# A change to a kernel

A Trainium2 kernel in raw Bass. Each change is traced through the code before it is run; then its result is given, and at the end why.

## The inputs

From the reference program:

~~~python
D_MODEL = 1024
BATCH = 1
SEQ = 1024
DEPTH = 1
DEC_BATCH = 1
DEC_SEQ = 32
PAST_LEN = 1024
CHUNK = 64
N_META = 16
HEAD_DIM = 64
FOX_HEADS = 8
SB_HEADS = 8
FOX_WIDTH = FOX_HEADS * HEAD_DIM
SB_WIDTH = SB_HEADS * HEAD_DIM
Q_BLOCK = 128
NORM_EPS = 1e-6
MASK_VALUE = -1e30
PEER_HEADS = 8
PEER_N_KEYS = 128
PEER_N_EXPERTS = PEER_N_KEYS * PEER_N_KEYS
PEER_DK = 256
PEER_HALF = PEER_DK // 2
PEER_TOPK = 16
PEER_BLOCK = 256
IN_SIZES = (FOX_WIDTH, FOX_WIDTH, FOX_WIDTH, FOX_HEADS, SB_WIDTH, SB_WIDTH, SB_WIDTH, D_MODEL, D_MODEL)
IN_WIDTH = sum(IN_SIZES)
SPLIT_POINTS = tuple(int(s) for s in np.cumsum(IN_SIZES)[:-1])
kernel_name = "gated_fox_stickbreak_peer_stream_step"
_drawn_inputs = setup_inputs
def setup_inputs(seed: int = 0) -> dict:
    key = jax.random.key(seed)
    ks = jax.random.split(key, 24)
    nrm = lambda k, shape, s=1.0: jax.random.normal(k, shape, jnp.float32) * s
    cache_len = N_META + PAST_LEN
    return {
        "x_prompt": nrm(ks[0], (BATCH, SEQ, D_MODEL)),
        "x_sample": nrm(ks[1], (DEC_BATCH, DEC_SEQ, D_MODEL)),
        "cache_fox_k": nrm(ks[2], (DEPTH, DEC_BATCH, cache_len, FOX_HEADS, HEAD_DIM)),
        "cache_fox_v": nrm(ks[3], (DEPTH, DEC_BATCH, cache_len, FOX_HEADS, HEAD_DIM)),
        "cache_fox_logf": jax.nn.log_sigmoid(2.0 + nrm(ks[4], (DEPTH, DEC_BATCH, cache_len, FOX_HEADS), 0.5)),
        "cache_sb_k": nrm(ks[5], (DEPTH, DEC_BATCH, cache_len, SB_HEADS, HEAD_DIM)),
        "cache_sb_v": nrm(ks[6], (DEPTH, DEC_BATCH, cache_len, SB_HEADS, HEAD_DIM)),
        "meta_tokens": nrm(ks[7], (N_META, D_MODEL)),
        "norm_mix": 1.0 + nrm(ks[8], (DEPTH, D_MODEL), 0.02),
        "w_in": nrm(ks[9], (DEPTH, D_MODEL, IN_WIDTH), D_MODEL ** -0.5),
        "b_forget": 2.0 + nrm(ks[10], (DEPTH, FOX_HEADS), 0.1),
        "fox_q_norm": 1.0 + nrm(ks[11], (DEPTH, HEAD_DIM), 0.02),
        "fox_k_norm": 1.0 + nrm(ks[12], (DEPTH, HEAD_DIM), 0.02),
        "w_o_fox": nrm(ks[13], (DEPTH, FOX_WIDTH, D_MODEL), FOX_WIDTH ** -0.5),
        "w_o_sb": nrm(ks[14], (DEPTH, SB_WIDTH, D_MODEL), SB_WIDTH ** -0.5),
        "w_out": nrm(ks[15], (DEPTH, D_MODEL, D_MODEL), D_MODEL ** -0.5),
        "norm_ffn": 1.0 + nrm(ks[16], (DEPTH, D_MODEL), 0.02),
        "w_peer_q": nrm(ks[17], (DEPTH, D_MODEL, PEER_HEADS * PEER_DK), D_MODEL ** -0.5),
        "peer_sub_keys_1": nrm(ks[18], (DEPTH, PEER_N_KEYS, PEER_HALF), PEER_HALF ** -0.5),
        "peer_sub_keys_2": nrm(ks[19], (DEPTH, PEER_N_KEYS, PEER_HALF), PEER_HALF ** -0.5),
        "expert_u": nrm(ks[20], (DEPTH, PEER_N_EXPERTS, D_MODEL), D_MODEL ** -0.5),
        "expert_v": nrm(ks[21], (DEPTH, PEER_N_EXPERTS, D_MODEL), PEER_HEADS ** -0.5),
    }
def setup_inputs(seed=0):
    import zlib
    import numpy as np
    out = dict(_drawn_inputs(seed))
    spreads = {}
    factors = {'cache_fox_logf': 74.27,
     'norm_mix': 2.693,
     'fox_q_norm': 5.33,
     'fox_k_norm': 3.129,
     'norm_ffn': 4.852}
    for name, (base, spread) in spreads.items():
        noise = np.random.default_rng([zlib.crc32(name.encode()), seed]).standard_normal(out[name].shape)
        drawn = base * np.exp(spread * noise) if base else spread * noise
        out[name] = __import__('jax').numpy.asarray(drawn.astype(out[name].dtype))
    for name, factor in factors.items():
        out[name] = (out[name] * factor).astype(out[name].dtype)
    return out
~~~

## The kernel

This version passes the check below. Parts that the changes do not touch are left out, as marked.

~~~python
from contextlib import ExitStack
import concourse.bass as bass
from concourse import mybir
F32 = mybir.dt.float32
F32R = mybir.dt.float32r
BF16 = mybir.dt.bfloat16
U32 = mybir.dt.uint32
ALU = mybir.AluOpType
ACT = mybir.ActivationFunctionType
AX = mybir.AxisListType
P = 128
D = 1024
KD = D // P
HEADS = 8
DH = 64
WID = HEADS * DH
META = 16
NP = META + 1024
NS = 32
PAST = META + 1024
KS = PAST + NS
T = NP + NS
TILES = -(-T // P)
LAST = T - (TILES - 1) * P
SAMPLES = TILES - 1
# ... lines 26 to 28 left out
BANK = 512
START = 1
NK = 128
TOPK = 16
PAIRS = HEADS // 2
PW = 2 * DH
LOT = 4
# ... lines 36 to 42 stand in the diff
ARENA = 22640
def rows_of(t):
    return P if t != SAMPLES else LAST
def first_row(t):
    return t * P
def query_rows(t):
    return P if t != SAMPLES else NS
# ... lines 50 to 63 left out
    def __init__(self, eng, sem, base=0):
        self.eng, self.sem, self.base, self.n = eng, sem, base, 0
    def __call__(self, ins):
        self.n += 1
        ins.then_inc(self.sem, 1)
        self.eng.wait_ge(self.sem, self.base + self.n)
QK = (0, 1, 3, 4)
# ... lines 71 to 81 stand in the diff
    def __init__(self):
        self.staged, self.normed, self.turned = {}, {}, {}
# ... lines 84 to 90 stand in the diff
                    staged += 1
                    self.staged[g, c, ti] = staged
                    slot = self.slot(c, ti)
                    if c in (1, 2, 4, 5):
                        slots[slot] += 16 * len(row_parts(t))
                    if c >= 6:
                        slots[slot] += 16
# ... lines 98 to 101 left out
                    if c in QK:
                        banks[turned % NT] += 16 * len(positions(t))
                        self.t_stored[turned] = banks[turned % NT]
                        self.turned[g, c, ti] = turned
                        turned += 1
            self.all_staged.append(staged)
            self.all_turned.append(turned)
            self.all_normed.append(normed)
# ... lines 110 to 116 stand in the diff
    if t != SAMPLES:
        return [(j, META + j * P, P) for j in range(t + 1)] + [(8, 0, META)]
    return [(j, META + j * P, P) for j in range(8)] + [(8, 0, META), (9, PAST, NS)]
def turn_groups(t):
    blocks = key_blocks(t)
    return [blocks[i:i + 4] for i in range(0, len(blocks), 4)]
class Plan:
    def __init__(self):
# ... lines 125 to 160 left out
        self.pair_loaded, total = [], [0, 0]
        for i, (g, sub, hp) in enumerate(self.pairs):
            total[i % 2] += 16 * (12 if sub[0] == SAMPLES else 8)
            self.pair_loaded.append(total[i % 2])
# ... lines 165 to 171 stand in the diff
            count = self.tiles[g][0] * LOTS - first - (0 if NEW[g] else LEFT)
            total, done = sum(w for _, _, w in steps), 0
            for step, kind, w in steps:
                a = first + int(done * count / total + 1e-6)
# ... lines 176 to 186 left out
def merge_steps(tiles):
    steps = [("outputs",), ("y", 0), ("y", 1), ("merged",), ("h", 0), ("h", 1), ("norm",), ("turned",)]
# ... lines 189 to 196 left out
ALL_SLOTS = (TILES - 1) * NK + NK // 4
# ... lines 198 to 201 left out
def stream(nc, io, dram, keep, consts):
    plan = Plan()
    proj = Projections()
    cq = keep["cq"]
    ident, ident_b, masks, iota16 = consts["ident"], consts["ident_b"], consts["masks"], consts["iota16"]
    slots = ALL_SLOTS
    dve_slots = [sum(plan.on_dve(i) for i in range(k)) for k in range(slots + 1)]
    pe_slots = [k - n for k, n in enumerate(dve_slots)]
    with ExitStack() as ctx:
        sb = lambda n, s, d=F32: ctx.enter_context(nc.sbuf_tensor(n, s, d))
        sem = lambda n: ctx.enter_context(nc.semaphore(n))
# ... lines 213 to 229 left out
        g_mix = sb("g_mix", [P, KD])
# ... lines 231 to 236 left out
        def carve(*shape):
            n = 1
            for x in shape:
                n *= x
            at[0] += n
            assert at[0] <= ARENA, at[0]
            flat = arena[:, at[0] - n:at[0]]
            if len(shape) == 1:
                return flat
            names = "abcd"[:len(shape)]
            return flat.rearrange(f"p ({' '.join(names)}) -> p {' '.join(names)}", **{x: y for x, y in zip(names[1:], shape[1:])})
# ... lines 248 to 263 left out
        ot = carve(KD, 2 * P)
        merged_at = at[0]
        mt = carve(KD, 2 * P)
        xh = [carve(D) for _ in range(2)]
        project_end = at[0]
        g_row = carve(D)
        qh = [carve(2, 2 * P) for _ in range(2)]
        rest = [carve(4, NK) for _ in range(2)]
        top = [carve(2, HEADS, TOPK) for _ in range(2)]
        idx = [carve(2, HEADS, TOPK).bitcast(U32) for _ in range(2)]
        idf = carve(2, HEADS, TOPK)
        sc, ex, ci = carve(HEADS, TOPK), carve(HEADS, TOPK), carve(HEADS, TOPK).bitcast(U32)
        cab, caf = carve(2, HEADS, TOPK).bitcast(U32), carve(2, HEADS, TOPK)
# ... lines 277 to 290 stand in the diff
        ct = carve(1 + META + 2 * P)[0:HEADS]
        at[0] = project_end
        tst = [carve(BANK) for _ in range(2)]
# ... lines 294 to 302 stand in the diff
        rest2 = mt
        pv = ctx.enter_context(nc.psum_tensor("pv", [P, D], F32))
        pb = ctx.enter_context(nc.psum_tensor("pb", [P, 6, BANK], F32))
        po = pb[:, 5, 0:DH]
        pt, pf = pb[:, 4, :], pb[:, 5, :]
# ... lines 308 to 319 stand in the diff
        logf_ready, lt_ready, lt_out = sem("logf_ready"), sem("lt_ready"), sem("lt_out")
        c_ready, cq_ready, cq_out = sem("c_ready"), sem("cq_ready"), sem("cq_out")
        sk_in = sem("sk_in")
# ... lines 323 to 330 left out
        gates_in = [sem(f"gates_in{i}") for i in range(2)]
        x_in = [sem(f"x_in_m{i}") for i in range(2)]
# ... lines 333 to 359 left out
        def slot_index(k):
            t, j = tile_of(k), k - tile_of(k) * NK
            return rows_u[:, t % 4, j:j + 1] if t != SAMPLES else rows_pk[:, j:j + 1]
        def lot_gates(b):
            t, j = tile_of(b * LOT), b * LOT - tile_of(b * LOT) * NK
            return gw[:, t % 4, j:j + LOT] if t != SAMPLES else gw_pk[:, j:j + LOT]
        def wave_heads(g):
            return g * HEADS
        def banks_before(g):
# ... lines 369 to 378 stand in the diff
            g, c = divmod(n, 2 * COLS + CHUNKS)
            used = g * (COLS + 4)
            if not NEW[g]:
                c += 2 * COLS
                used -= COLS
            if c < 2 * COLS:
                if c % 2:
                    eng.wait_ge(proj_ready, proj.staged[g, c // 2, len(NEW[g]) - 1])
# ... lines 387 to 393 left out
            elif c % 2 == 0:
                eng.wait_ge(chunk_used, used + COLS + c // 2 + 1)
# ... lines 396 to 399 left out
        with nc.Block() as block:
            @block.sync
            def _(sp):
# ... lines 403 to 426 left out
                def load_ck(i):
# ... lines 428 to 432 left out
                    sp.dma_start(ck[i % 3][0:r, 0:w], src[h:h + 1, 0:w].to_broadcast([r, w])).then_inc(ck_in[i % 3], 16)
# ... lines 434 to 444 left out
                def pack_samples():
# ... lines 446 to 448 left out
                    for i in range(4):
                        part, cols = slice(i * NS, (i + 1) * NS), slice(i * NS, (i + 1) * NS)
                        sp.dma_start(rows_pk[part, :], rows_u[0:NS, t % 4, cols]).then_inc(packed, 16)
                        sp.dma_start(gw_pk[part, :], gw[0:NS, t % 4, cols]).then_inc(packed, 16)
                        if i:
                            sp.dma_start(nr[t % 3][part, :], nr[t % 3][0:NS, :]).then_inc(packed, 16)
                def load_rows(g):
                    if g:
# ... lines 457 to 463 stand in the diff
                    for ti, t in enumerate(NEW[g]):
                        r = rows_of(t)
                        sp.dma_start(xr[ti][0:r], io["x"][first_row(t):first_row(t) + r, :]).then_inc(xr_in[ti], 16)
                def store_forget(g):
                    sp.wait_ge(logf_ready, g + 1)
                    for ti, t in enumerate(NEW[g]):
# ... lines 470 to 479 stand in the diff
                        sp.dma_start(g_mix[:], io["norm_mix"]).then_inc(small_in, 16)
                        sp.dma_start(gam[:, 0, :], io["fox_q_norm"].partition_broadcast(P)).then_inc(small_in, 16)
                        sp.dma_start(gam[:, 1, :], io["fox_k_norm"].partition_broadcast(P)).then_inc(small_in, 16)
                        sp.dma_start(bf[:], io["b_forget"].partition_broadcast(P)).then_inc(small_in, 16)
                        sp.dma_start(wff[:], io["w_ff"].rearrange("(k p) n -> p k n", p=P)).then_inc(small_in, 16)
                        sp.dma_start(ls[:, 0:PAST], io["cache_logf_t"]).then_inc(small_in, 16)
# ... lines 486 to 491 left out
                    for c in range(COLS):
# ... lines 493 to 497 left out
                        if c == 7 and g:
                            for i in range(NT):
                                sp.wait_ge(t_stored[i], proj.all_t[g][i])
                            for ti in range(len(NEW[g])):
                                sp.wait_ge(s_stored[proj.slot(4, ti)], proj.s_stored[g, 4, ti])
                                sp.wait_ge(s_stored[proj.slot(5, ti)], proj.s_stored[g, 5, ti])
                            load_pair(plan.first_pair[g])
# ... lines 505 to 511 stand in the diff
                for g, tiles in enumerate(plan.tiles):
                    if NEW[g]:
                        project(g)
# ... lines 515 to 526 left out
                    for ti, t in enumerate(tiles):
                        r = query_rows(t)
                        sp.dma_start(gate[ti][0:r], dram["gates"][first_row(t):first_row(t) + r, :].rearrange("p (k n) -> p k n", k=KINDS)).then_inc(gates_in[ti], 16)
                    for ti, t in enumerate(tiles):
                        r = query_rows(t)
                        sp.dma_start(xh[ti][0:r], io["x"][first_row(t):first_row(t) + r, :]).then_inc(x_in[ti], 16)
# ... lines 533 to 535 left out
                    for ti, t in enumerate(tiles):
                        r = query_rows(t)
                        sp.wait_ge(h_added, 2 * tiles[0] + len(tiles) + ti + 1)
                        sp.dma_start(dram["h"][first_row(t):first_row(t) + r, :], xh[ti][0:r]).then_inc(h_stored, 16)
# ... lines 540 to 544 left out
            def _(pool):
# ... lines 546 to 584 left out
            def _(pe):
                def scores(n):
# ... lines 587 to 589 left out
                    half = slice(hh * DH, (hh + 1) * DH)
                    pe.wait_ge(pair_in[pair % 2], plan.pair_loaded[pair])
                    for m, c0, c1 in plan.pieces[n]:
# ... lines 593 to 596 left out
                        mm = nc.tensor.matmul(pb[0:r, m % 3, 0:c1 - c0], qt[k][pair % 2][half, tj * P:tj * P + r],
                                              kt[k][pair % 2][half, c0:c1], start=True, stop=not masked)
                        if masked:
                            m0 = max(diag_at, c0)
                            mm = nc.tensor.matmul(pb[0:r, m % 3, m0 - c0:c1 - c0], ident_b[:, 0:r],
                                                  masks[:, k, m0 - diag_at:c1 - diag_at], start=False, stop=True)
                        mm.then_inc(scored, 1)
                def turn(n, group):
# ... lines 605 to 611 left out
                    for j, (slot, c0, w) in enumerate(blocks):
                        mm = nc.tensor.transpose(pb[0:w, 3 + i % 2, j * P:j * P + r], prob[k][plan.kind_no[n] % 2][0:r, c0:c0 + w],
                                                 ident[0:r, 0:r])
                    mm.then_inc(turned, 1)
                def values(n):
# ... lines 617 to 622 left out
                    for j, (slot, c0, w) in enumerate(blocks):
                        mm = nc.tensor.matmul(po[0:r], probt[n % 2][0:w, slot, 0:r],
# ... lines 625 to 627 left out
                def background(b):
                    t = tile_of(b * LOT)
                    for k in range(b * LOT, (b + 1) * LOT):
# ... lines 631 to 638 left out
                        for c in range(2):
                            mm = nc.tensor.matmul(pv[:, c * BANK:(c + 1) * BANK], diag[n % ND][:],
                                                  uv[k % NU][:, 1, c * BANK:(c + 1) * BANK], start=n == first, stop=n == last)
                        mm.then_inc(valued, 1)
                def fold():
                    pe.wait_ge(sel_made, 1)
                    pe.wait_ge(closed, 1)
                    for c in range(2):
                        mm = nc.tensor.matmul(pv[0:NS, c * BANK:(c + 1) * BANK], sel[:], held[SAMPLES % 2][:, c * BANK:(c + 1) * BANK],
# ... lines 648 to 665 left out
                def merge(g):
# ... lines 667 to 670 left out
                    def turn_outputs():
                        pe.wait_ge(o_out, plan.end[g])
                        for ti, t in enumerate(tiles):
# ... lines 674 to 676 left out
                            for k in range(KINDS):
                                for f in range(4):
                                    mm = nc.tensor.transpose(pturn[:, k * 4 + f, 0:r], o[k][ti][0:r, f * P:(f + 1) * P], ident[0:r, 0:r])
                            mm.then_inc(o_turned, 1)
                    def project_outputs(c):
                        pe.wait_ge(ot_out, tiles[-1] + 1)
                        for k in range(KINDS):
                            n = chunk(c * 2 + k)
                            pe.wait_ge(chunk_in[n % NW], 16 * (n // NW + 1))
                            for ti, t in enumerate(tiles):
# ... lines 687 to 689 left out
                                for f in range(4):
                                    mm = nc.tensor.matmul(pb[0:r, ti * 2 + k, :], ot[:, k * 4 + f, ti * P:ti * P + r],
# ... lines 692 to 696 left out
                    def turn_merged():
                        for ti, t in enumerate(tiles):
# ... lines 699 to 702 left out
                            for f in range(KD):
                                mm = nc.tensor.transpose(pturn[:, f, 0:r], gate[ti][0:r, 0, f * P:(f + 1) * P], ident[0:r, 0:r])
                            mm.then_inc(m_turned, 1)
                    def project_merged(c):
                        pe.wait_ge(mt_out, tiles[-1] + 1)
                        for half in range(2):
                            n = chunk(4 + c * 2 + half)
                            pe.wait_ge(chunk_in[n % NW], 16 * (n // NW + 1))
                            for ti, t in enumerate(tiles):
                                r = query_rows(t)
                                for f in range(4):
                                    mm = nc.tensor.matmul(pb[0:r, ti * 2 + c, :], mt[:, half * 4 + f, ti * P:ti * P + r],
# ... lines 715 to 720 left out
                    def turn_normed():
                        for ti, t in enumerate(tiles):
# ... lines 723 to 726 left out
                            for f in range(KD):
                                mm = nc.tensor.transpose(pturn[:, f, 0:r], nr[t % 3][0:r, f * P:(f + 1) * P], ident[0:r, 0:r])
                            mm.then_inc(n_turned, 1)
                    def queries(h):
# ... lines 731 to 736 left out
                        for half in range(2):
                            for f in range(KD):
                                mm = nc.tensor.matmul(pb[:, 4 + h % 2, half * 2 * P:half * 2 * P + width],
# ... lines 740 to 742 left out
                    def scores_of(h):
                        pe.wait_ge(q_out, wave_heads(g) + h + 1)
                        for ti, t in enumerate(tiles):
# ... lines 746 to 749 left out
                            for half in range(2):
                                mm = nc.tensor.matmul(pb[0:r, i % 4, (h % 2 * 2 + half) * P:(h % 2 * 2 + half + 1) * P],
                                                      qh[h % 2][:, half, ti * P:ti * P + r], skt[:, half, :], start=True, stop=True)
                            if h % 2:
                                mm.then_inc(s_ready, 1)
                        if h % 2 == 0:
                            mm.then_inc(s_made, 1)
# ... lines 757 to 773 left out
                                scores_of(h)
                        beside(("merge", g, s))
                def project(g):
                    tiles = NEW[g]
# ... lines 778 to 784 stand in the diff
                        n = chunk_no(g, 2 * c + half)
                        pe.wait_ge(chunk_in[n % NW], 16 * (n // NW + 1))
                        w = wring[n % NW].rearrange("p (k n) -> p k n", k=4)
                        for ti, t in enumerate(tiles):
                            r = rows_of(t)
# ... lines 790 to 796 stand in the diff
                        if half == 0:
                            mm.then_inc(chunk_used, 1)
                    def turn_column(c, ti):
                        n, r = proj.turned[g, c, ti], rows_of(tiles[ti])
                        if c < 2:
                            pe.wait_ge(normed, proj.normed[g, c, ti])
                        else:
                            pe.wait_ge(staged, proj.staged[g, c, ti])
                        if n:
                            pe.wait_ge(col_turned_out, n)
                        for f in range(4):
                            mm = nc.tensor.transpose(pt[:, f * P:f * P + r], stage[proj.slot(c, ti)][0:r, f * P:(f + 1) * P], ident[0:r, 0:r])
                        mm.then_inc(col_turned, 1)
                    def turn_logs():
                        pe.wait_ge(logf_ready, g + 1)
                        for ti, t in enumerate(tiles):
                            r = rows_of(t)
                            mm = nc.tensor.transpose(pf[0:HEADS, ti * P:ti * P + r], logf[0:r, ti, :], ident[0:r, 0:r])
                        mm.then_inc(lt_ready, 1)
                    def turn_sums():
                        pe.wait_ge(c_ready, g + 2)
                        at = 1 if g else 1 + META
                        for ti, t in enumerate(tiles):
                            src = ct[:, at + ti * P:at + (ti + 1) * P] if t != SAMPLES else cs[:, PAST:KS]
                            mm = nc.tensor.transpose(pf[0:query_rows(t), ti * HEADS:(ti + 1) * HEADS], src, ident[0:HEADS, 0:HEADS])
                        mm.then_inc(cq_ready, 1)
                    if g:
                        pe.wait_ge(s_used, banks_before(g))
# ... lines 825 to 839 stand in the diff
                            turn_sums()
                        beside(("project", g, c))
                for g in range(len(WAVES)):
                    if NEW[g]:
                        project(g)
# ... lines 845 to 858 left out
            def _(act):
                step = Chain(act, act_step)
                def magnitudes(n):
# ... lines 862 to 870 left out
                    for m, c0, c1 in plan.pieces[n]:
                        act.wait_ge(scored, m + 1)
                        nc.scalar.activation(z[0:r, c0:c1], pb[0:r, m % 3, 0:c1 - c0], ACT.Copy)
                        nc.scalar.activation(mag[0:r, c0:c1], pb[0:r, m % 3, 0:c1 - c0], ACT.Abs).then_inc(piece_taken[1], 1)
# ... lines 875 to 1009 left out
                def project(g):
                    tiles = NEW[g]
                    def turn_out_column(c, ti):
                        n, r = proj.turned[g, c, ti], rows_of(tiles[ti])
                        act.wait_ge(col_turned, n + 1)
                        if n >= NT:
                            act.wait_ge(t_stored[n % NT], proj.t_stored[n - NT])
# ... lines 1017 to 1019 left out
                    def store_column(c):
                        for ti, t in enumerate(tiles):
                            r, sem = rows_of(t), s_stored[proj.slot(c, ti)]
                            row = stage[proj.slot(c, ti)]
                            if c == 1:
                                act.wait_ge(normed, proj.normed[g, c, ti])
                                store_rows(act, (io["fk_p"], io["fk_s"]), row, t, sem)
                            elif c in (2, 4, 5):
                                act.wait_ge(staged, proj.staged[g, c, ti])
                                store_rows(act, {2: (io["fv_p"], io["fv_s"]), 4: (io["sk_p"], io["sk_s"]), 5: (io["sv_p"], io["sv_s"])}[c],
                                           row, t, sem)
                            elif c >= 6:
                                act.wait_ge(staged, proj.staged[g, c, ti])
                                act.dma_start(dram["gates"][first_row(t):first_row(t) + r, (c - 6) * BANK:(c - 5) * BANK], row[0:r]).then_inc(sem, 16)
                    def store_turned(c):
                        for ti, t in enumerate(tiles):
                            n = proj.turned[g, c, ti]
                            act.wait_ge(col_turned_out, n + 1)
                            for r0, w, at in positions(t):
                                act.dma_start(dram[SCRATCH[c]][:, at:at + w].rearrange("(g p) t -> p g t", p=P),
                                              tst[n % NT].rearrange("p (g t) -> p g t", g=4)[:, :, r0:r0 + w]).then_inc(t_stored[n % NT], 16)
                    def take_column(c, ti):
                        r, slot = rows_of(tiles[ti]), proj.slot(c, ti)
                        act.wait_ge(proj_ready, proj.staged[g, c, ti])
                        if c >= 2:
                            if c - 2 in QK:
# ... lines 1046 to 1052 stand in the diff
                            r = rows_of(t)
                            act.wait_ge(hms, proj.normed[g, c, ti])
                            nc.scalar.activation(hs[0:r, ti, 1, :], hs[0:r, ti, 0, :], ACT.Sqrt).then_inc(hrt, 1)
                    def logs():
                        act.wait_ge(ff_mag, tiles_to(g + 1))
                        for ti, t in enumerate(tiles):
                            r = rows_of(t)
                            step(nc.scalar.activation(ffa[0:r, ti], ffa[0:r, ti], ACT.Exp, scale=-1.0))
                            nc.scalar.activation(ffa[0:r, ti], ffa[0:r, ti], ACT.Ln, bias=1.0).then_inc(ff_log, 1)
                    def take_logs():
                        act.wait_ge(lt_ready, g + 1)
                        if g:
# ... lines 1065 to 1073 stand in the diff
                        r = rows_of(t)
                        act.wait_ge(xr_in[ti], 16 * (g + 1))
                        nc.scalar.activation(xr[ti][0:r], xr[ti][0:r], ACT.Square, accum_out=ss[0:r, ti:ti + 1]).then_inc(rows_sq, 1)
                    for ti, t in enumerate(tiles):
                        r = rows_of(t)
                        act.wait_ge(ms_ready, tiles_to(g) + ti + 1)
                        nc.scalar.activation(rstd[0:r, ti:ti + 1], ss[0:r, ti:ti + 1], ACT.Sqrt).then_inc(rt_ready, 1)
# ... lines 1081 to 1113 left out
            def _(dve):
# ... lines 1115 to 1227 left out
                def pick_experts(t, ti, part):
# ... lines 1229 to 1242 left out
                    elif part == 3:
                        nc.vector.tensor_tensor(ex[0:r], sc[0:r], sc[0:r, :, 0:1].to_broadcast([r, HEADS, TOPK]), ALU.subtract).then_inc(shifted, 1)
# ... lines 1245 to 1266 left out
                def numbers(r, i):
# ... lines 1268 to 1271 left out
                    last = mark(nc.vector.tensor_tensor(hit[0:r], hit[0:r], idf[0:r, i].unsqueeze(2).to_broadcast(grid), ALU.mult))
                    dve.wait_ge(picked, last)
                    last = mark(nc.vector.tensor_reduce(picked_e[0:r, i], hit[0:r], AX.X, ALU.add))
                    dve.wait_ge(picked, last)
                def merge(g):
                    tiles = plan.tiles[g]
                    def merge_rows(c):
                        cols = slice(c * BANK, (c + 1) * BANK)
                        for ti, t in enumerate(tiles):
                            r = query_rows(t)
                            dve.wait_ge(gates_in[ti], 16 * (g + 1))
                            dve.wait_ge(y_ready, 2 * tiles[0] + c * len(tiles) + ti + 1)
                            for k in range(KINDS):
                                ins = nc.vector.tensor_tensor(gate[ti][0:r, k, cols], gate[ti][0:r, k, cols], pb[0:r, ti * 2 + k, :], ALU.mult)
                                if k == 0:
                                    ins.then_inc(dve_step, 1)
                                    step.n += 1
                            step(ins)
                            nc.vector.tensor_tensor(gate[ti][0:r, 0, cols], gate[ti][0:r, 0, cols], gate[ti][0:r, 1, cols],
                                                    ALU.add).then_inc(merged, 1)
                    def add_rows(c):
                        cols = slice(c * BANK, (c + 1) * BANK)
                        for ti, t in enumerate(tiles):
                            r = query_rows(t)
                            dve.wait_ge(x_in[ti], 16 * (g + 1))
                            dve.wait_ge(h_ready, 2 * tiles[0] + c * len(tiles) + ti + 1)
                            nc.vector.tensor_tensor(xh[ti][0:r, cols], xh[ti][0:r, cols], pb[0:r, ti * 2 + c, :], ALU.add).then_inc(h_added, 1)
                    def norm():
                        dve.wait_ge(g_in, 16 * (g + 1))
                        for ti, t in enumerate(tiles):
                            r = query_rows(t)
                            dve.wait_ge(h_sq, t + 1)
                            nc.vector.tensor_scalar(st[0:r, 1:2], st[0:r, 0:1], 1.0 / D, EPS, ALU.mult, ALU.add).then_inc(h_ms, 1)
# ... lines 1305 to 1307 left out
                            nc.vector.tensor_tensor(nr[t % 3][0:r], nr[t % 3][0:r], g_row[0:r], ALU.mult).then_inc(nr_ready, 1)
# ... lines 1309 to 1324 left out
                def project(g):
                    tiles = NEW[g]
                    def head_norms(c):
                        for ti, t in enumerate(tiles):
                            r = rows_of(t)
                            row = stage[proj.slot(c, ti)][0:r]
                            dve.wait_ge(staged, proj.staged[g, c, ti])
                            step(nc.vector.tensor_tensor(sq[0:r], row, row, ALU.mult))
                            step(nc.vector.tensor_reduce(hs[0:r, ti, 0, :], sq[0:r].rearrange("p (h d) -> p h d", h=HEADS), AX.X, ALU.add))
                            nc.vector.tensor_scalar(hs[0:r, ti, 0, :], hs[0:r, ti, 0, :], 1.0 / DH, EPS, ALU.mult, ALU.add).then_inc(hms, 1)
                        for ti, t in enumerate(tiles):
                            r = rows_of(t)
                            by_head = stage[proj.slot(c, ti)][0:r].rearrange("p (h d) -> p h d", h=HEADS)
                            dve.wait_ge(hrt, proj.normed[g, c, ti])
                            step(nc.vector.reciprocal(hs[0:r, ti, 2, :], hs[0:r, ti, 1, :]))
                            step(nc.vector.tensor_tensor(by_head, by_head, hs[0:r, ti, 2, :].unsqueeze(2).to_broadcast([r, HEADS, DH]), ALU.mult))
                            nc.vector.tensor_tensor(by_head, by_head, gam[0:r, c, :].unsqueeze(1).to_broadcast([r, HEADS, DH]),
                                                    ALU.mult).then_inc(normed, 1)
                    def forget():
                        dve.wait_ge(ff_ready, g + 1)
                        for ti, t in enumerate(tiles):
# ... lines 1346 to 1349 left out
                            nc.vector.tensor_tensor(ffa[0:r, ti], ffa[0:r, ti], ffz[0:r, ti], ALU.max).then_inc(ff_mag, 1)
                    def logs():
                        dve.wait_ge(ff_log, tiles_to(g + 1))
                        for ti, t in enumerate(tiles):
                            r = rows_of(t)
                            step(nc.vector.tensor_scalar(ffz[0:r, ti], ffz[0:r, ti], 0.0, None, ALU.min))
                            ins = nc.vector.tensor_tensor(logf[0:r, ti], ffz[0:r, ti], ffa[0:r, ti], ALU.subtract)
                            if ti < len(tiles) - 1:
                                step(ins)
# ... lines 1359 to 1365 stand in the diff
                        nc.vector.tensor_tensor_scan(ct[:, 0:1 + n], one.to_broadcast([HEADS, 1 + n]), lt[:, 0:1 + n], 0.0,
                                                     ALU.mult, ALU.add).then_inc(c_ready, 1)
                        if not g:
                            nc.vector.tensor_tensor_scan(cs, one.to_broadcast([HEADS, KS]), ls, 0.0, ALU.mult, ALU.add).then_inc(c_ready, 1)
                        dve.wait_ge(c_ready, g + 2)
                        step(nc.vector.tensor_copy(carry[:], ct[:, n:n + 1]))
                    def take_sums():
                        dve.wait_ge(cq_ready, g + 1)
                        for ti, t in enumerate(tiles):
                            r = query_rows(t)
                            nc.vector.tensor_copy(cq[0:r, t, :], pf[0:r, ti * HEADS:(ti + 1) * HEADS]).then_inc(cq_out, 1)
# ... lines 1377 to 1386 stand in the diff
                        nc.vector.tensor_scalar(ss[0:r, ti:ti + 1], ss[0:r, ti:ti + 1], 1.0 / D, EPS, ALU.mult, ALU.add).then_inc(ms_ready, 1)
                    for ti, t in enumerate(tiles):
                        r = rows_of(t)
                        dve.wait_ge(rt_ready, tiles_to(g) + ti + 1)
                        nc.vector.reciprocal(rstd[0:r, ti:ti + 1], rstd[0:r, ti:ti + 1]).then_inc(rstd_ready, 1)
# ... lines 1392 to 1414 left out
def constants(nc, consts):
    with ExitStack() as ctx:
        made = ctx.enter_context(nc.semaphore("made"))
        with nc.Block() as block:
            @block.gpsimd
            def _(pool):
# ... lines 1421 to 1432 left out
def build(nc, io):
    dram = {
# ... lines 1435 to 1437 left out
    dram = {n: nc.dram_tensor(f"scratch_{n}", list(s), F32, kind="Internal").ap() for n, s in dram.items()}
# ... lines 1439 to 1486 left out
    for n, shape, _ in OUTPUTS:
# ... lines 1488 to 1491 left out
~~~

## The check

Each version is built for the chip and then run in the instruction-level simulator with its race detector on. The run must end, and the outputs must be finite and agree with the reference within bounds. A version can fail by a data race, a semaphore race, a deadlock, NaN or inf, wrong values, a read of memory that it has not written, or a refusal by the build. The simulator fills memory that was never written with NaN and refuses most reads of bytes that still belong to an earlier tile. The race detector takes semaphore waits and drains, with what follows from them, as order. Queue order serves between TensorE's matmuls and transposes, except in the row-tile case below; on another engine it does not order a compute instruction's write after an earlier compute instruction's read, whatever the distance. It also counts as data races, when nothing orders them, two engines on one PSUM bank and 32-partition quadrant, reads included; two matmuls from different row tiles of one tiling mode into one bank and quadrant; and two Pool instructions in which different Q7 cores both read or both write the same 16 partitions, the cores being counted from each operand's start partition. A wait on an engine's compute instruction covers its earlier compute instructions. Most reads of SBUF or PSUM bytes last written under another tensor's name are refused, padding included.

## Change 1, to the kernel above

~~~diff
--- before.py
+++ after.py
@@ -36,7 +36,7 @@
 NU = 10
 ND = 4
 LOTS = NK // LOT
-WAVES = (((0, 1),), ((2, 3),), ((4, 5),), ((6, 7),), ((8,),))
+WAVES = (((0,),), ((1, 2),), ((3, 4),), ((5, 6),), ((7,),), ((8,),))
 CHUNKS = 16
 NW = 3
 CW = 4 * BANK
@@ -71,11 +71,10 @@
 COLS = 10
 NT = 4
 SCRATCH = ("q_fox", "k_fox", None, "q_sb", "k_sb")
-NEW = [(0, 1, SAMPLES), (2, 3), (4, 5), (6, 7), ()]
-ABREAST = 3
+NEW = [(0, SAMPLES), (1, 2), (3, 4), (5, 6), (7,), ()]
 SHARE = {"project": 1.4, "attend": 0.8, "outputs": 0.7, "y": 1.3, "merged": 0.7, "h": 1.3, "norm": 0.7, "turned": 0.7,
          "queries": 0.9, "halves": 0.9, "experts": 0.75}
-LEFT = 16
+LEFT = 8
 ON_VECTOR = {"project": 4, "y": 4, "h": 4, "outputs": 2, "merged": 2, "norm": 2, "turned": 2, "queries": 2, "halves": 0, "experts": 0,
              "samples": 1}
 class Projections:
@@ -84,7 +83,7 @@
         self.s_stored, self.t_stored = {}, {}
         self.all_staged, self.all_turned, self.all_normed, self.all_s, self.all_t = [], [], [], [], []
         staged = normed = turned = 0
-        slots, banks = [0] * 2 * ABREAST, [0] * NT
+        slots, banks = [0] * 4, [0] * NT
         for g, tiles in enumerate(NEW):
             for c in range(COLS):
                 for ti, t in enumerate(tiles):
@@ -110,7 +109,7 @@
             self.all_s.append(list(slots))
             self.all_t.append(list(banks))
     def slot(self, c, ti):
-        return c % 2 * 2 + ti if ti < 2 else 4 + c % 2
+        return c % 2 * 2 + ti
 def keys_of(t):
     return META + (t + 1) * P if t != SAMPLES else KS
 def key_blocks(t):
@@ -165,7 +164,7 @@
         self.tiles = [sum(subs, ()) for subs in WAVES]
         self.lots, self.kind_of = {}, {}
         for g in range(1, len(WAVES)):
-            steps = [(("project", g, c), "project", SHARE["project"]) for c in range(COLS if NEW[g] else 0)]
+            steps = [(("project", g, c), "project", SHARE["project"] * len(NEW[g]) / 2) for c in range(COLS if NEW[g] else 0)]
             steps += [(("attend", g, s), "attend", SHARE["attend"]) for s in range(self.end[g] - self.first[g])]
             steps += [(("merge", g, s), name[0], SHARE[name[0]]) for s, name in enumerate(merge_steps(self.tiles[g]))]
             first = self.tiles[g - 1][0] * LOTS
@@ -277,14 +276,14 @@
         picked_e = carve(2, HEADS, TOPK)
         rows_f = carve(NK)
         sm = carve(2, HEADS)
-        xt = ot
+        xt, xr = ot, xh
         at[0] = gates_at
         stage = [carve(BANK) for _ in range(4)]
         sq = carve(BANK)
         tst_more = [carve(BANK) for _ in range(2)]
-        ss, rstd = carve(ABREAST), carve(ABREAST)
-        hs = carve(ABREAST, 3, HEADS)
-        ffz, ffa, logf = carve(ABREAST, HEADS), carve(ABREAST, HEADS), carve(ABREAST, HEADS)
+        ss, rstd = carve(2), carve(2)
+        hs = carve(2, 3, HEADS)
+        ffz, ffa, logf = carve(2, HEADS), carve(2, HEADS), carve(2, HEADS)
         assert at[0] <= merged_at - KD * 2 * P
         at[0] = merged_at
         lt = carve(1 + META + 2 * P)[0:HEADS]
@@ -294,9 +293,6 @@
         tst += tst_more
         assert at[0] <= ARENA - KINDS * (KS + 10 * PW + 2 * P)
         ls, cs = carve(KS)[0:HEADS], carve(KS)[0:HEADS]
-        xt_s = carve(KD, LAST)
-        xr = xh + [carve(D)]
-        stage += [carve(BANK) for _ in range(2)]
         n2t = ot
         hit = gate[0].rearrange("p k (h n) -> p (k h) n", h=HEADS // 2).rearrange("p h (a b) -> p h a b", a=TOPK)
         cand = gate[1].rearrange("p k (h n) -> p (k h) n", h=HEADS // 2)
@@ -308,12 +304,12 @@
         pturn = pb[:, 4:6, :].rearrange("p a (b n) -> p (a b) n", n=P)
         small_in = sem("small_in")
         xt_in, xg_ready = sem("xt_in"), sem("xg_ready")
-        xr_in = [sem(f"xr_in{i}") for i in range(ABREAST)]
+        xr_in = [sem(f"xr_in{i}") for i in range(2)]
         rows_sq, ms_ready, rt_ready, rstd_ready = sem("rows_sq"), sem("ms_ready"), sem("rt_ready"), sem("rstd_ready")
         proj_ready, staged = sem("proj_ready"), sem("staged")
         hms, hrt, normed = sem("hms"), sem("hrt"), sem("normed")
         col_turned, col_turned_out = sem("col_turned"), sem("col_turned_out")
-        s_stored = [sem(f"s_stored{i}") for i in range(2 * ABREAST)]
+        s_stored = [sem(f"s_stored{i}") for i in range(4)]
         t_stored = [sem(f"t_stored{i}") for i in range(NT)]
         v_stored, c_stored = sem("v_stored"), sem("c_stored")
         ff_ready, ff_mag, ff_log = sem("ff_ready"), sem("ff_mag"), sem("ff_log")
@@ -369,10 +365,6 @@
             return PAIRS * plan.tiles[g][0]
         def tiles_to(g):
             return sum(len(x) for x in NEW[:g])
-        def x_turned(ti, k, r):
-            return xt[:, k, ti * P:ti * P + r] if ti < 2 else xt_s[:, k, 0:r]
-        def column_bank(slot):
-            return pb[:, slot, :] if slot < 4 else pv[:, (slot - 4) * BANK:(slot - 3) * BANK]
         def chunk_no(g, c):
             return g * (2 * COLS + CHUNKS) + c - (0 if NEW[g] else 2 * COLS)
         def wait_chunk_used(eng, n):
@@ -457,7 +449,7 @@
                         sp.wait_ge(q_ready, wave_heads(g))
                     for ti, t in enumerate(NEW[g]):
                         r = rows_of(t)
-                        sp.dma_start(xt[:, :, ti * P:ti * P + r] if ti < 2 else xt_s,
+                        sp.dma_start(xt[:, :, ti * P:ti * P + r],
                                      io["x_t"][:, first_row(t):first_row(t) + r].rearrange("(k p) n -> p k n", p=P)).then_inc(xt_in, 16)
                     if g:
                         sp.wait_ge(h_stored, 16 * plan.tiles[g][0])
@@ -470,10 +462,10 @@
                         store_rows(sp, (io["logf_p"], io["logf_s"]), logf[:, ti, :], t, v_stored)
                     sp.wait_ge(c_ready, g + 2)
                     if g:
-                        t, n = NEW[g][0], 2 * P
+                        t, n = NEW[g][0], len(NEW[g]) * P
                         sp.dma_start(dram["c_p"][:, META + t * P:META + t * P + n], ct[:, 1:1 + n]).then_inc(c_stored, 16)
                     else:
-                        sp.dma_start(dram["c_p"][:, 0:META + 2 * P], ct[:, 1:1 + META + 2 * P]).then_inc(c_stored, 16)
+                        sp.dma_start(dram["c_p"][:, 0:META + P], ct[:, 1:1 + META + P]).then_inc(c_stored, 16)
                         sp.dma_start(dram["c_s"], cs).then_inc(c_stored, 16)
                 def project(g):
                     if not g:
@@ -505,7 +497,7 @@
                     sp.wait_ge(proj_ready, proj.all_staged[g])
                     sp.wait_ge(col_turned_out, proj.all_turned[g])
                     sp.wait_ge(cq_out, tiles_to(g + 1))
-                    for i in range(2 * ABREAST):
+                    for i in range(4):
                         sp.wait_ge(s_stored[i], proj.all_s[g][i])
                     sp.wait_ge(v_stored, 16 * (tiles_to(g + 1) + 1))
                     sp.wait_ge(c_stored, 16 * (g + 2))
@@ -778,7 +770,7 @@
                     def forget():
                         for ti, t in enumerate(tiles):
                             for k in range(KD):
-                                mm = nc.tensor.matmul(pf[0:rows_of(t), ti * HEADS:(ti + 1) * HEADS], x_turned(ti, k, rows_of(t)),
+                                mm = nc.tensor.matmul(pf[0:rows_of(t), ti * HEADS:(ti + 1) * HEADS], xt[:, k, ti * P:ti * P + rows_of(t)],
                                                       wff[:, k, :], start=k == 0, stop=k == KD - 1)
                         mm.then_inc(ff_ready, 1)
                     def column_half(c, half):
@@ -790,7 +782,7 @@
                             if c >= 2 and half == 0:
                                 pe.wait_ge(staged, proj.staged[g, c - 2, ti])
                             for f in range(4):
-                                mm = nc.tensor.matmul(column_bank(proj.slot(c, ti))[0:r], x_turned(ti, half * 4 + f, r), w[:, f, :],
+                                mm = nc.tensor.matmul(pb[0:r, proj.slot(c, ti), :], xt[:, half * 4 + f, ti * P:ti * P + r], w[:, f, :],
                                                       start=half == 0 and f == 0, stop=half == 1 and f == 3)
                             if half:
                                 mm.then_inc(proj_ready, 1)
@@ -825,15 +817,13 @@
                         pe.wait_ge(q_out, wave_heads(g))
                     else:
                         pe.wait_ge(small_in, 96)
-                    pe.wait_ge(xg_ready, KD * (g + 1) + 1)
+                    pe.wait_ge(xg_ready, KD * (g + 1))
                     forget()
                     for c in range(COLS):
                         for half in range(2):
                             column_half(c, half)
-                            if c - 1 in QK:
+                            if c - 1 in QK and half < len(tiles):
                                 turn_column(c - 1, half)
-                        if c - 1 in QK and len(tiles) > 2:
-                            turn_column(c - 1, 2)
                         if c == 4:
                             turn_logs()
                         elif c == 6:
@@ -1046,7 +1036,7 @@
                                 act.wait_ge(col_turned, proj.turned[g, c - 2, ti] + 1)
                             if proj.s_stored[g, c - 2, ti]:
                                 act.wait_ge(s_stored[slot], proj.s_stored[g, c - 2, ti])
-                        nc.scalar.activation(stage[slot][0:r], column_bank(slot)[0:r], ACT.Sigmoid if c >= 6 else ACT.Copy,
+                        nc.scalar.activation(stage[slot][0:r], pb[0:r, slot, :], ACT.Sigmoid if c >= 6 else ACT.Copy,
                                              scale=rstd[0:r, ti:ti + 1]).then_inc(staged, 1)
                     def roots(c):
                         for ti, t in enumerate(tiles):
@@ -1065,9 +1055,9 @@
                             n = len(tiles) * P
                             nc.scalar.activation(lt[:, 1:1 + n], pf[0:HEADS, 0:n], ACT.Copy).then_inc(lt_out, 1)
                         else:
-                            nc.scalar.activation(lt[:, 1 + META:1 + META + 2 * P], pf[0:HEADS, 0:2 * P], ACT.Copy).then_inc(lt_out, 1)
-                            nc.scalar.activation(ls[:, PAST:KS], pf[0:HEADS, 2 * P:2 * P + NS], ACT.Copy).then_inc(lt_out, 1)
-                            nc.scalar.activation(lt[:, 1:1 + META], pf[0:HEADS, 2 * P + NS:2 * P + LAST], ACT.Copy).then_inc(lt_out, 1)
+                            nc.scalar.activation(lt[:, 1 + META:1 + META + P], pf[0:HEADS, 0:P], ACT.Copy).then_inc(lt_out, 1)
+                            nc.scalar.activation(ls[:, PAST:KS], pf[0:HEADS, P:P + NS], ACT.Copy).then_inc(lt_out, 1)
+                            nc.scalar.activation(lt[:, 1:1 + META], pf[0:HEADS, P + NS:P + LAST], ACT.Copy).then_inc(lt_out, 1)
                     if g:
                         act.wait_ge(named, plan.tiles[g][0])
                     for ti, t in enumerate(tiles):
@@ -1359,7 +1349,7 @@
                             else:
                                 ins.then_inc(logf_ready, 1)
                     def running_sums():
-                        n = 2 * P if g else META + 2 * P
+                        n = len(tiles) * P if g else META + P
                         dve.wait_ge(lt_out, g + 3)
                         one = ones[0:HEADS, 0:1]
                         step(nc.vector.tensor_copy(lt[:, 0:1], carry[:]))
@@ -1377,10 +1367,9 @@
                     if not g:
                         dve.wait_ge(small_in, 96)
                     dve.wait_ge(xt_in, 16 * tiles_to(g + 1))
+                    w = P + rows_of(tiles[1]) if len(tiles) > 1 else P
                     for k in range(KD):
-                        nc.vector.tensor_scalar(xt[:, k, :], xt[:, k, :], g_mix[:, k:k + 1], None, ALU.mult).then_inc(xg_ready, 1)
-                    if not g:
-                        nc.vector.tensor_tensor(xt_s, xt_s, g_mix[:].unsqueeze(2).to_broadcast([P, KD, LAST]), ALU.mult).then_inc(xg_ready, 1)
+                        nc.vector.tensor_scalar(xt[:, k, 0:w], xt[:, k, 0:w], g_mix[:, k:k + 1], None, ALU.mult).then_inc(xg_ready, 1)
                     for ti, t in enumerate(tiles):
                         r = rows_of(t)
                         dve.wait_ge(rows_sq, tiles_to(g) + ti + 1)
~~~

### Trace

1. The diff, hunk by hunk.
 - `WAVES`: five waves of two tiles plus a last one become (0), (1,2), (3,4), (5,6), (7), (8).
 - `NEW`: (0,SAMPLES), (1,2), (3,4), (5,6), (7), (). `ABREAST` goes and `LEFT` is 8.
 - `Projections`: 4 stage slots, and `slot` = c%2*2+ti.
 - `Plan`: the project share is scaled by `len(NEW[g])/2`.
 - Arena: `xr = xh`; `ss`, `rstd`, `hs`, `ffz`, `ffa` and `logf` are sized for 2; `xt_s`, the third `xr` and two stages go.
 - Semaphores: 2 `xr_in`, 4 `s_stored`. The helpers `x_turned` and `column_bank` go.
 - SP: `xt` loads, the widths of `c_p` stores, and the `s_stored` loop.
 - PE: `forget`, `column_half`, the `xg_ready` count, and which columns are turned.
 - ACT: `take_column` reads `pb`; `take_logs` has new offsets.
 - DVE: `running_sums` width, and `xt` scaling over `0:w`.

2. Constants. T = 1040 + 32 = 1072, so TILES = 9, SAMPLES = 8 and LAST = 1072 - 1024 = 48 rows. `first_row` is t*128. The flattened `plan.tiles` is (0,), (1,2), (3,4), (5,6), (7,), (8,). Every tile 0..8 appears once in WAVES and once in NEW.

3. Space. The edited carves shrink, and `xt_s`, `xr[2]` and two stages are removed. Nothing grows, so the ARENA asserts hold where they held before.

4. `xt` in wave 0. The loads write `xt[:, :, 0:128]` and `xt[:, :, 128:176]`. The scale uses `w = P + rows_of(8)` = 176, exactly the written columns. Wave 4 has one tile and w = 128. Is any unwritten column read? PE reads `ti*P:ti*P + rows_of(t)`, at most 176 in wave 0. It does not. `xg_ready` gets KD increments a wave, and PE waits for 8*(g+1): 8, 16, ..., 40. That agrees. DVE's `xt_in` wait is 16*tiles_to(g+1): 32, 64, 96, 128, 144, and each tile gives 16. That agrees too.

5. `xr_in[ti]` is waited for at 16*(g+1). In NEW, waves 0..3 have two tiles and wave 4 has one. For ti=1 the increments reach 16, 32, 48, 64 in waves 0..3, and wave 4 asks only for ti=0 at 80. Both agree, because the shorter tuple comes only at the end.

6. Column banks. The slots are 0..3, all in `pb`. Forget gates go to bank 5 and transposes to bank 4 (`pt`). `column_half` waits for `staged` of c-2 before it reuses a bank, so the slot pair alternates by parity of c. Turning: for c-1 in QK, halves 0 and 1 turn tiles 0 and 1, and `half < len(tiles)` skips the second in wave 4. `proj.turned` numbers c, then ti, which is the same order. `t_stored` and `s_stored` come from the same class. This closes.

7. Forget logs. Wave 0's transposes fill `pf[0:8, 0:128]` and `pf[0:8, 128:176]`. ACT takes 0:P for the prompt, P:P+32 for the samples and P+32:P+48 for the meta rows, giving 3 increments of `lt_out`; DVE waits for g+3 = 3. Wave 1 makes 4, and g+3 = 4. `running_sums` has n = 144 in wave 0, covering `lt[:, 0:145]`, all of it written (column 0 by the carry copy, 1..16 meta, 17..144 prompt). The carry is `ct[:, 144]`. Wave 4 has n = 128, and ACT writes 1..128. `c_p` stores are 0:144, then META+128 onward for 256, and finally META+896 for 128, ending at 1040 = NP. Contiguous. `turn_sums` reads `ct` from 17 for tile 0 and `cs[:, PAST:KS]` for SAMPLES. Closed.

8. The merge counters that use tile numbers. `y_ready` is waited for at `2*tiles[0] + c*len(tiles) + ti + 1`. Wave 0 asks 1, 2; wave 1 asks 3, 4, 5, 6; wave 2 asks 7 and up. Consecutive tiles keep this gap-free. `h_added` for the SP store in wave 1 is 2+2+0+1 = 5 and then 6. This agrees also.

9. The merge counters that use the wave number and ti. SP loads
 `sp.dma_start(gate[ti][0:r], ...).then_inc(gates_in[ti], 16)` for `ti, t in enumerate(tiles)`, and the same for `x_in[ti]`. DVE waits `dve.wait_ge(gates_in[ti], 16 * (g + 1))` in `merge_rows` and `dve.wait_ge(x_in[ti], 16 * (g + 1))` in `add_rows`. Does ti=1 keep up with g?
 Before the change, tiles were (0,1), (2,3), (4,5), (6,7), (8,), so `gates_in[1]` stood at 16, 32, 48, 64 in waves 0..3 and the last wave asked only for ti=0. It matched.
 After the change:
 - Wave 0, tiles (0,): `gates_in[0]` = 16, `gates_in[1]` = 0. DVE asks `gates_in[0] >= 16`. Passes.
 - Wave 1, tiles (1,2): `gates_in[0]` = 32, `gates_in[1]` = 16. For ti=0 DVE asks 32 and passes. For ti=1 it asks 16*(1+1) = 32 and has 16.
 - Wave 2 would bring `gates_in[1]` to 32, if SP got there.

10. Can SP reach wave 2's gate loads before DVE passes? In wave 1, after the gate and x loads, SP executes `sp.wait_ge(h_added, 2 * tiles[0] + len(tiles) + ti + 1)` = 5. `h_added` is incremented only in DVE's `add_rows`, printed after `merge_rows` in step order (`merge_steps`: "y" before "h"). With wave 0's 2 increments, it cannot reach 5 while DVE is held in `merge_rows(0)` of wave 1. SP's queue therefore holds at `h_added`, and DVE at `gates_in[1]`. A cycle, independent of timing.

11. Could a left-out line raise `gates_in[1]`? The old schedule had loads exactly matching the waits, 16 per wave. Lines 515-526 and 533-535 are unseen, but the printed loads are the ones that carry these semaphores, and an unseen 16 more in wave 0 would have let the passing kernel's waits be met early. The diff changes none of those lines. A single-DMA semaphore value below 32 cannot satisfy the wait.

12. The remaining places, briefly. `xr = xh` drops a third buffer; SP still waits for `h_stored` >= 16*tiles[g][0] before it reloads `xr`: 16 in wave 1 (tile 0 stored), 48 in wave 2. Correct. `chunk_no` still counts 36 chunks a wave and subtracts 20 for the empty NEW in wave 5. The scaled SHARE only spreads lots: wave 1 spreads 32-0-8 = 24. `pair_loaded` depends on `sub[0] == SAMPLES` and alternates with pairs. Some of the expert pipeline is left out; nothing printed there fails before wave 1's merge.

13. Weighing. Wave 0 projection and its counters close, and no printed access races earlier. The wait on `gates_in[1]` in wave 1 is short by 16 on every schedule, with `x_in[1]` short in the same way behind it. The forecast is a hang: DVE waits for a value that only wave 2's load could supply, and SP is held by `h_added`.

Verdict before the run: it deadlocks (chance of passing: 3 in 100).

### Result

The version deadlocked.

~~~text
DeadlockException: Deadlock detected!
simulate(): machine quiescent with 40 timeline(s) still parked — deadlock:
  Core 0: SP waits for PE, PE waits for DVE, DVE waits for SP.
  Core 0: SP is stuck at I-375 (DMACopy, kernel.py:429): chunk_used (Sem162) is 25 and must be >= 26. PE I-6900 (Matmult, kernel.py:683) would add 1, but comes 3 instructions after I-6897, where PE is stuck; 48 more instructions would add to it.
  Core 0: PE 
~~~

## Trying a fix

Step 9 found it. DVE "waits for SP" at wave 1's `gates_in[1]`, 16 against 32; PE therefore never supplies the 26th `chunk_used`. SP is held there, not at step 10's `h_added`. The message is cut before DVE's line. `x_in[1]` has the same slip.

~~~diff
--- before.py
+++ after.py
@@ -1270,5 +1270,5 @@
                         for ti, t in enumerate(tiles):
                             r = query_rows(t)
-                            dve.wait_ge(gates_in[ti], 16 * (g + 1))
+                            dve.wait_ge(gates_in[ti], 16 * sum(len(x) > ti for x in plan.tiles[:g + 1]))
                             dve.wait_ge(y_ready, 2 * tiles[0] + c * len(tiles) + ti + 1)
                             for k in range(KINDS):
@@ -1284,5 +1284,5 @@
                         for ti, t in enumerate(tiles):
                             r = query_rows(t)
-                            dve.wait_ge(x_in[ti], 16 * (g + 1))
+                            dve.wait_ge(x_in[ti], 16 * sum(len(x) > ti for x in plan.tiles[:g + 1]))
                             dve.wait_ge(h_ready, 2 * tiles[0] + c * len(tiles) + ti + 1)
                             nc.vector.tensor_tensor(xh[ti][0:r, cols], xh[ti][0:r, cols], pb[0:r, ti * 2 + c, :], ALU.add).then_inc(h_added, 1)
~~~

Wave sizes 1, 2, 2, 2, 1, 1 make the waits for `ti` 1 ask 16, 32, 48 in waves 1 to 3, exactly the loads issued; `ti` 0 keeps 16 a wave. No space or increment changes. The printed `xr_in` counts already hold. The main risk is a second fault in left-out lines of the expert pipeline or buffer reuse, first reached after wave 1's merge. Chance of passing: 76 in 100.

The patched version passed the check.

The pass confirms that the two recounted waits break the cycle in the simulator; the patched version was not run on a chip. The patch cures the fault: it asks for exactly the loads issued, adds no order and gives up no part of the change. The two lines were not tested apart, so the `x_in[1]` shortage rests on the count. Counting each slot's loads in `Plan` would serve as well.

## Why change 1 failed

A wait on a per-slot semaphore has to count the waves that load that slot, which the loops over `tiles` decide, not the wave number. The old `WAVES` had its only one-tile wave last, so `g + 1` was also slot 1's load count wherever slot 1 was used. A chip would hang too (not run): the Trainium skill on debugging hangs lists unsatisfiable semaphore waits as a cause.

The trace in hindsight. The forecast was right, and step 9 decided it.

Step 10 is false in "SP's queue therefore holds at `h_added`", and step 13 repeats it as "SP is held by `h_added`". SP stops at an earlier wait, for `chunk_used`, so PE is a third member of the cycle, missing from the trace. The DVE end and the missing load are as traced.

Step 11 inferred that the unseen lines add nothing to `gates_in[1]`; the deadlock bears this out. Two side statements are false without touching the verdict. Step 1 says "five waves of two tiles plus a last one", but the old `WAVES` had four waves of two tiles plus a last one. Step 12 gives wave 1 a spread of "32-0-8 = 24", but the code subtracts `(0 if NEW[g] else LEFT)` and `NEW[1]` is not empty, so the count is 32 - 0 - 0 = 32. The patched version's pass also settles, for the simulator, that what steps 3 to 8 and 12 cover holds no fault that the check finds.

To carry over. When a change regroups tiles into waves of unequal size, recount each per-slot semaphore over the waves that really load that slot, and compare it with any wait written in terms of the wave number.
